# A change to a kernel

A Trainium2 kernel in raw Bass. Each change is traced through the code before it is run; then its result is given, and at the end why.

## The inputs

From the reference program:

~~~python
D_MODEL = 1024
BATCH = 1
SEQ = 512
DEPTH = 2
PLE_DIM = 256
HEAD_DIM = 64
N_Q_HEADS = 16
N_KV_HEADS = 4
Q_PER_KV = N_Q_HEADS // N_KV_HEADS
WINDOW = 128
BLOCK = 128
ROPE_THETA = 10000.0
ATT_Q = N_Q_HEADS * HEAD_DIM
ATT_KV = N_KV_HEADS * HEAD_DIM
RW_HEADS = 16
RW_HEAD = 64
RW_DIM = RW_HEADS * RW_HEAD
DECAY_RANK = 64
ICLR_RANK = 64
GATE_RANK = 160
RW_SHIFT_COLS = 3 * RW_DIM + DECAY_RANK + ICLR_RANK + GATE_RANK
D_IN = ATT_Q + 2 * ATT_KV + RW_SHIFT_COLS + 2 * D_MODEL
FFN_DIM = 2816
CONV_W = 3
NORM_EPS = 1e-6
GN_EPS = 64e-5
POOL_WINDOWS = (2, 4, 8, 16)
N_POOL_GROUPS = len(POOL_WINDOWS)
POOL_GROUP_DIM = D_MODEL // 8
POOL_DIM = N_POOL_GROUPS * POOL_GROUP_DIM
N_HEADS = D_MODEL // 128
QK_NOPE = 64
QK_ROPE = 32
V_DIM = 64
Q_LORA = 384
KV_LORA = 256
ATTN_DIM = N_HEADS * V_DIM
Q_BLOCK = 128
D_FF = 4 * D_MODEL
N_MOD = 6
EPS = 1e-6
IN_SPLITS = (POOL_DIM, Q_LORA, KV_LORA, QK_ROPE, D_MODEL, D_MODEL)
D_IN_2 = sum(IN_SPLITS)
def setup_inputs(seed=0):
    out = dict(first_inputs(seed))
    for name, value in second_inputs(seed + 1).items():
        if name != "x":
            out[name + "_2"] = value
    return out
def setup_inputs(seed=0):
    import zlib
    import numpy as np
    out = dict(_drawn_inputs(seed))
    spreads = {}
    factors = {'att_sinks': 4.512,
     'rw_gn_b': 5.179,
     'conv_b': 4.865,
     'ln1_g_2': 8.0,
     'ln2_g_2': 8.0,
     'b_ada_2': 6.409,
     'q_norm_g_2': 8.0,
     'w_uq_2': 5.505,
     'kv_norm_g_2': 8.0,
     'w_uk_2': 6.332,
     'pool_scale_2': 8.0,
     'final_g_2': 2.828}
    for name, (base, spread) in spreads.items():
        noise = np.random.default_rng([zlib.crc32(name.encode()), seed]).standard_normal(out[name].shape)
        drawn = base * np.exp(spread * noise) if base else spread * noise
        out[name] = __import__('jax').numpy.asarray(drawn.astype(out[name].dtype))
    for name, factor in factors.items():
        out[name] = (out[name] * factor).astype(out[name].dtype)
    return out
~~~

## The kernel

This version passes the check below. Parts that the changes do not touch are left out, as marked.

~~~python
from contextlib import ExitStack
import numpy as np
import concourse.bass as bass
from concourse import mybir
F32 = mybir.dt.float32
F32R = mybir.dt.float32r
I32 = mybir.dt.int32
ACT = mybir.ActivationFunctionType
ALU = mybir.AluOpType
AX = mybir.AxisListType
ADD, SUB, MUL, MAX = ALU.add, ALU.subtract, ALU.mult, ALU.max
P = 128
TOK = 512
BLK = 4
# ... lines 15 to 28 left out
PAIRS = 8
# ... lines 30 to 34 left out
LEVELS = 6
CB = 64
# ... lines 37 to 59 left out
for _name, _n in (("ident", 128), ("ones", 128), ("eps6", 1), ("epsgn", 1), ("freq1", 1), ("bd", 128), ("bdswap", 128), ("identc", CB), ("lvl", LEVELS * CB),
# ... lines 61 to 65 left out
class Steps:
    def __init__(self, *names, first=None):
        self.at = {n: i + 1 for i, n in enumerate(names)}
        self.first = {n: i + 1 for i, n in enumerate(first or names)}
        self.n = len(names)
        assert set(self.first) == set(self.at)
    def __call__(self, turn, name):
        return turn * self.n + self.at[name] if turn else self.first[name]
# ... lines 74 to 112 left out
def column_sums(pe, b, src, first, end):
    for c in range(BLK):
        for u in range(2):
            last = pe.matmul(b["ps"][half(u), b["norm_bank"], c:c + 1], src[:, c * P + 64 * u:c * P + 64 * u + 64],
                             b["c"]("ones")[:, 0:1], start=first and c == 0, stop=end, skip_group_check=True)
# ... lines 118 to 126 left out
        last = column_sums(pe, b, b["sq"][:, i % 2], False, i == KD - 1)
# ... lines 128 to 133 left out
        last = pe.transpose(b["rstd"][:, c * P:(c + 1) * P], rt[:, c:c + 1].broadcast_to([P, P]), b["c"]("ident"))
# ... lines 135 to 146 left out
def split_matmuls(pe, ps, left, right, n, start=True, stop=True):
    last = None
# ... lines 149 to 224 left out
def mods_pe(pe, s, b, g):
    pe.wait_ge(s["md_v"], ADA_K * ADA_N * (g + 1))
    for j in range(4):
        for u in range(2):
            last = pe.matmul(b["ps"][half(u), b["norm_bank"], 4 * g + j:4 * g + j + 1],
# ... lines 230 to 265 left out
ANGLE = Steps("float", "angle", "t0", "r0", "a0", "b0", "c0", "h0", "m0", "t1", "r1", "a1", "b1", "c1", "m1")
# ... lines 267 to 275 left out
            dve.tensor_copy(ang, pos).then_inc(step, 1)
            continue
        dve.wait_ge(step, at - 1)
        if x == "angle":
            dve.tensor_scalar(ang, ang, b["c"](freq), None, MUL).then_inc(step, 1)
        elif x[0] == "t":
            dve.tensor_scalar(turn, ang, float(1 / TWO_PI), 0.25 if x == "t0" else 0.0, MUL, ADD).then_inc(step, 1)
        elif x[0] == "r":
            dve.tensor_scalar(turn, turn, MAGIC, -MAGIC, ADD, ADD).then_inc(step, 1)
        elif x[0] == "a":
            if x == "a1":
                dve.wait_ge(s[name + "_sin"], 1)
            dve.scalar_tensor_tensor(out=red, in0=turn, scalar=-TURN1, in1=ang, op0=MUL, op1=ADD).then_inc(step, 1)
        elif x[0] in "bc":
            dve.scalar_tensor_tensor(out=red, in0=turn, scalar=-(TURN2 if x[0] == "b" else TURN3), in1=red, op0=MUL, op1=ADD) \
                .then_inc(step, 1)
        elif x == "h0":
            dve.tensor_scalar(red, red, float(np.pi / 2), None, ADD).then_inc(step, 1)
        else:
            dve.tensor_scalar(red, red, 3.1415925, -3.1415925, ALU.min, MAX).then_inc(step, 1)
def angle_sine(act, s, b, name, i, dst):
    act.wait_ge(s[name + "_step"], ANGLE(0, f"m{i}"))
    act.activation(dst, b["tab_" + name][:, 3], ACT.Sin).then_inc(s[name + "_sin"], 1)
GEMM = Steps("r", "k", "g", "w", "a", "v", first=("k", "r", "g", "w", "a", "v"))
EV = Steps("r", "k", "g", "w", "a", "v", first=("k", "r", "w", "a", "g", "v"))
MIX = Steps("dr", "r", "dk", "k", "dv", "v", first=("dk", "k", "dr", "r", "dv", "v"))
PREP_V = Steps("c0", "c1", "c2", "c3", "cm", "fe", "cx", "kkr", "big", "rn", "kk", "b", "na", "nr", "kf", "ks", "rk",
               first=("kkr", "c0", "c1", "c2", "c3", "cm", "fe", "cx", "big", "rn", "kk", "b", "kf", "ks", "na", "nr", "rk"))
PREP_G = Steps("bt", "bh", "kt", "kh")
PREP_A = Steps("sqk", "en", "ep", "epx", "f", "rt", first=("sqk", "rt", "en", "ep", "epx", "f"))
SSQ_P = Steps("ssq", "rn")
FRONT_P = Steps("trA", "trB", "trK", "trV", *[f"T{i}" for i in range(8)])
FRONT_A = Steps("trA", "trB", "trK", "trV")
FRONT_V = Steps(*[f"T{i}" for i in range(8)])
INV_G = Steps("m00", "m01", *[f"m{l}{h}" for l in range(1, LEVELS) for h in range(2)])
INV_P = Steps("X00", "X01", *[f"{m}{l}{h}" for l in range(1, LEVELS) for m, h in
                              (("W", 0), ("W", 1), ("X", 0), ("T", 0), ("X", 1), ("T", 1))
                              if not (m == "X" and l == LEVELS - 1)])
INV_A = Steps("d00", "d01", "d10", "d11", "X00", "X01", *[f"W{l}{h}" for l in range(1, LEVELS) for h in range(2)])
INV_V = Steps("t00", "T00", "t01", "T01", *[f"{m}{l}{h}" for l in range(1, LEVELS) for h in range(2) for m in "XT"
# ... lines 316 to 322 stand in the diff
RWKV_SEMS = ["lo_hi", "lo_lo", "prep_g", "y_out", "lo_mm", "lo_z", "lo_d", "lo_mix", "lo_act", "gemm_p", "gemm_ev", "mix", "prep_v", "prep_a",
             "ssq_p", "front_p", "front_a", "front_v", "inv_g", "inv_p", "inv_a", "inv_v",
             "tail_p", "tail_a", "tail_v", "post_p", "post_a", "post_v"]
T_BANK = (6, 7, 0, 1, 4, 5, 2, 3)
TR_BANK = {"trA": 4, "trB": 5, "trK": 2, "trV": 3}
BANK_U, BANK_Z, BANK_RY, BANK_GV, BANK_M, BANK_N, BANK_S = 4, 2, 6, 6, 4, 5, {"S2": 2, "S3": 3}
G_BANK = {"r": 0, "k": 0, "v": 0, "g": 1, "w": 0, "a": 1}
START_BANK = {("g", 0, "k"): 3, ("g", 0, "g"): 4, ("g", 0, "w"): 5, ("g", 0, "a"): 7, ("g", 0, "r"): 0, ("g", 0, "v"): 1,
              ("ssq", 0): 2, ("rn", 0): 2, ("g", 1, "k"): 1}
FILL = {(PAIRS - 2, "r"): 0, (PAIRS - 2, "k"): 1, (PAIRS - 1, "v"): 2, (PAIRS - 1, "r"): 3, (PAIRS - 1, "k"): 4}
QEARLY = 6
def shared_order():
    order = [("lo", i) for i in range(3)]
    order += [("g", 0, x) for x in "krgwav"] + [("ssq", 0), ("rn", 0), ("g", 1, "r"), ("g", 1, "k")]
    for p in range(PAIRS):
        order += [("f", p, "T2"), ("f", p, "T3")]
        if p + 1 < PAIRS:
            order += [("g", p + 1, x) for x in "gwav"]
        else:
            order += [("q", FILL[p, "v"])]
        if p:
            order += [("post", p - 1, "bonus")]
        order += [("g", p + 2, "r") if p + 2 < PAIRS else ("q", FILL[p, "r"])]
        if p:
            order += [("post", p - 1, "mean")]
        if p + 1 < PAIRS:
            order += [("ssq", p + 1)]
        order += [("g", p + 2, "k") if p + 2 < PAIRS else ("q", FILL[p, "k"])]
        if p:
            order += [("post", p - 1, "var")]
        if p + 1 < PAIRS:
            order += [("rn", p + 1)]
        if p:
            order += [("post", p - 1, "rr")]
        order += [("t", p, "Y")]
    order += [("post", PAIRS - 1, x) for x in POST_P.at] + [("q", QEARLY - 1)]
    banks, before, last = {}, {}, {}
    for key in order:
        if key[0] == "lo":
            bank = key[1]
# ... lines 363 to 373 left out
        last[bank] = key
    return banks, before
SHARED, BEFORE = shared_order()
def freed_count(s, key):
# ... lines 378 to 389 left out
    if key[0] == "t":
        return s["tail_v"], TAIL_V(key[1], "Y")
# ... lines 392 to 394 left out
    return s["post_v"], POST_V(p, {"bonus": "bv", "mean": "d", "rr": "yl"}[x])
# ... lines 396 to 401 left out
def half(h):
    return slice(64 * h, 64 * h + 64)
def vhalf(h):
    return slice(64 - 64 * h, 128 - 64 * h)
def block(c):
    return slice(CB * c, CB * c + CB)
def rwkv_gemm_pe(pe, s, b, ring, p, x, part=0, parts=1):
    if part == 0:
        ring.held = ring.take(pe)
        claim(pe, s, b, "g", p, x)
    n = KD // parts
    high, low = columns_of(ring.held, KD)
    at = n * part
    last = split_matmuls(pe, rwkv_bank(b, "g", p, x), (lambda k: high(at + k), lambda k: low(at + k)),
                         tiles_of(b["hh"][:, at:at + n], b["hl"][:, at:at + n]), n, start=part == 0, stop=part == parts - 1)
    if part == parts - 1:
        last.then_inc(s["gemm_p"], 1)
def early_query_pe(pe, s, b, ring, i, part=0, parts=1):
    if part == 0:
        ring.held = ring.take(pe)
        claim(pe, s, b, "q", i)
    n = KD // parts
    high, low = columns_of(ring.held, KD)
    at = n * part
    last = split_matmuls(pe, rwkv_bank(b, "q", i), (lambda k: high(at + k), lambda k: low(at + k)),
                         tiles_of(b["hh"][:, at:at + n], b["hl"][:, at:at + n]), n, start=part == 0, stop=part == parts - 1)
    if part == parts - 1:
        last.then_inc(s["qkv_p"], 1)
def early_query_act(act, s, b, i):
    act.wait_ge(s["qkv_p"], i + 1)
    act.activation(b["qz"][:, i], rwkv_bank(b, "q", i), ACT.Copy).then_inc(s["q_z"], 1)
# ... lines 433 to 437 left out
        ps = claim(pe, s, b, "g", p, y)
        split_matmuls(pe, ps, columns_of(w, n, at=j * P), tiles_of(b["loh"][:, first:3], b["lol"][:, first:3]), n) \
            .then_inc(s["gemm_p"], 1)
def head_sums(pe, ps, src, b):
    for c in range(BLK):
        for u in range(2):
            last = pe.matmul(ps[half(u), 2 * c:2 * c + 2], src[:, c * P + 64 * u:c * P + 64 * u + 64], b["c"]("bd")[:, 0:P:64],
# ... lines 445 to 448 left out
        last = pe.transpose(ps[:, c * P:(c + 1) * P], wide[:, c * P:(c + 1) * P], b["c"]("ident"))
# ... lines 450 to 455 left out
    ps = claim(pe, s, b, "ssq", p)
# ... lines 457 to 459 left out
    ps = claim(pe, s, b, "rn", p)
    pe.wait_ge(s["prep_v"], PREP_V(p, "rn"))
    head_spread(pe, ps, b["sqk"], b).then_inc(s["ssq_p"], 1)
def rwkv_turn_pe(pe, s, b, p, x):
    q = p % 2
    src, step = {"trA": (b["ar"][:, q, :, 0], "na"), "trB": (b["bh"], "bh"), "trK": (b["kh"], "kh"), "trV": (b["v"][:, q], "v")}[x]
    if x == "trA":
# ... lines 467 to 469 left out
        if p:
            pe.wait_ge(s["tail_v"], TAIL_V(p - 1, "M21"))
    elif x == "trV":
        pe.wait_ge(s["mix"], MIX(p, "v"))
        if p:
            pe.wait_ge(s["tail_v"], TAIL_V(p - 1, "S3"))
    else:
        pe.wait_ge(s["prep_g"], PREP_G(p, step))
        if p:
            pe.wait_ge(*((s["tail_a"], TAIL_A(p - 1, "N1")) if x == "trB" else (s["tail_v"], TAIL_V(p - 1, "S2"))))
    ps = b["ps"][:, TR_BANK[x]]
    for c in range(BLK):
        blk = src[:, c] if x == "trA" else src[:, c * P:(c + 1) * P]
        last = pe.transpose(ps[:, c * P:(c + 1) * P], blk, b["c"]("ident"))
    last.then_inc(s["front_p"], 1)
def rwkv_front_pe(pe, s, b, p):
    q = p % 2
    pe.wait_ge(s["prep_v"], PREP_V(p, "nr"))
    if p:
        pe.wait_ge(s["tail_v"], TAIL_V(p - 1, "YL1"))
    for m, left in enumerate((b["bt"], b["kt"])):
        pe.wait_ge(s["prep_g"], PREP_G(p, ("bt", "kt")[m]))
        for cc in range(2):
# ... lines 493 to 498 left out
            for c in (2 * cc, 2 * cc + 1):
                for h in range(2):
                    last = pe.matmul(b["ps"][:, T_BANK[i + h], (c % 2) * 256:(c % 2) * 256 + 256],
                                     left[half(h), c * P:(c + 1) * P], b["ar"][half(h), q, c].rearrange("p a t -> p (a t)"),
# ... lines 503 to 505 left out
def rwkv_gv_pe(pe, s, b, p):
    pe.wait_ge(s["front_v"], FRONT_V(p, "T7"))
    ps = b["ps"][:, BANK_GV]
    for h in range(2):
        for c in range(BLK):
            for u in range(2):
                last = pe.matmul(ps[half(u), (2 * c + h) * 64:(2 * c + h) * 64 + 64], b["TK"][:, h, c, 0, half(u)],
                                 b["Vt"][:, c, vhalf(h)], start=True, stop=True)
    last.then_inc(s["tail_p"], 1)
def rwkv_inv_pe(pe, s, b, p, amid, between):
    def into(u, bank, c, left, right):
        return pe.matmul(b["ps"][half(u), bank, block(c)], left[:, block(c)], right[:, block(c)], start=True, stop=True)
    for h in range(2):
        pe.wait_ge(s["inv_v"], INV_V(p, f"T0{h}"))
        for c in range(BLK):
            for u in range(2):
                last = pe.matmul(b["ps"][half(1 - u), 4 + h, block(c)], b["XT"][half(u), h, block(c)], b["c"]("identc")[half(u)],
                                 start=True, stop=True)
        last.then_inc(s["inv_p"], 1)
    for l in range(1, LEVELS):
        for h in range(2):
            pe.wait_ge(s["inv_g"], INV_G(p, f"m{l}{h}"))
            if l > 1:
                pe.wait_ge(s["inv_v"], INV_V(p, f"X{l - 1}{h}"))
            else:
                pe.wait_ge(s["inv_a"], INV_A(p, f"X0{h}"))
            for c in range(BLK):
                for u in range(2):
                    last = into(u, 2 + h, c, b["TM"][half(1 - u), h, l % 2], b["X"][half(1 - u), h])
            last.then_inc(s["inv_p"], 1)
        amid(l)
        for h in range(2):
            pe.wait_ge(s["inv_a"], INV_A(p, f"W{l}{h}"))
            if l > 1:
                pe.wait_ge(s["inv_v"], INV_V(p, f"T{l - 1}{h}"))
            for c in range(BLK):
                if l < LEVELS - 1:
                    for u in range(2):
                        last = into(1 - u, 4 + h, c, b["XT"][half(u), h], b["Wc"][half(u), h])
                    if c == BLK - 1:
                        last.then_inc(s["inv_p"], 1)
                for u in range(2):
                    last = into(u, 6 + h, c, b["Wc"][half(u), h], b["XT"][half(u), h])
            last.then_inc(s["inv_p"], 1)
        between(l)
def rwkv_tail_pe(pe, s, b, ring, p):
    def ahead(part):
        if p + 2 < PAIRS:
# ... lines 554 to 581 stand in the diff
        for h in range(2):
            last = pe.matmul(ps[half(h), c * P + 64 * h:c * P + 64 * h + 64], b["Wm"][:, h, c, half(h)], b["Bt"][:, c, half(h)],
                             start=True, stop=True)
    last.then_inc(s["tail_p"], 1)
    ps = b["ps"][:, BANK_N]
    for c in range(3):
        into = [ps[half(h), c * P + 64 - 64 * h:c * P + 128 - 64 * h] for h in range(2)]
        for h in range(2):
            pe.matmul(into[h], b["Bt"][:, c, half(h)], b["Wm"][:, h, c, vhalf(h)], start=True, stop=False, skip_group_check=True)
        for h in range(2):
            last = pe.matmul(into[h], b["Kt"][:, c, half(h)], b["Vt"][:, c, vhalf(h)], start=False, stop=True,
                             skip_group_check=True)
    last.then_inc(s["tail_p"], 1)
    for h in range(2):
        for c in range(BLK):
            pe.matmul(b["ps"][:, BANK_RY + h, c * P:(c + 1) * P], b["Wm"][:, h, c], b["TB"][:, h, c, 1], start=c == 0, stop=False,
                      skip_group_check=True)
    for c in range(BLK):
        for h in range(2):
            last = pe.matmul(b["ps"][vhalf(h), BANK_RY + h, c * P:(c + 1) * P], b["Vt"][:, c, vhalf(h)], b["TK"][:, h, c, 1],
                             start=False, stop=True, skip_group_check=True)
            if c == BLK - 1:
                last.then_inc(s["tail_p"], 1)
    for c, x in ((1, "S2"), (2, "S3")):
        if c == 1:
            pe.wait_ge(s["tail_a"], TAIL_A(p, "N1"))
            pe.wait_ge(s["tail_v"], TAIL_V(p, "M21"))
# ... lines 609 to 615 stand in the diff
    ps = claim(pe, s, b, "t", p, "Y")
    pe.wait_ge(s["tail_v"], TAIL_V(p, "S3"))
    for c in (1, 2, 3):
        last = pe.matmul(ps[:, c * P:(c + 1) * P], b["N"][:, c - 1], b["RY"][:, c * P:(c + 1) * P], start=True, stop=True)
    last.then_inc(s["tail_p"], 1)
    if p + 1 < PAIRS:
        rwkv_turn_pe(pe, s, b, p + 1, "trV")
def rwkv_post_pe(pe, s, b, p, x):
    ps = claim(pe, s, b, "post", p, x)
    if x == "bonus":
        pe.wait_ge(s["prep_v"], PREP_V(p, "rk"))
        last = pe.matmul(ps, b["c"]("bdswap"), b["rk"][:, p % 2], start=True, stop=True)
    elif x == "mean":
        pe.wait_ge(s["tail_v"], TAIL_V(p, "Y"))
        last = pe.matmul(ps, b["c"]("bd"), b["y"][:], start=True, stop=True)
    elif x == "var":
        pe.wait_ge(s["post_a"], POST_A(p, "sq"))
        last = head_sums(pe, ps, b["ysq"], b)
    else:
        pe.wait_ge(s["post_v"], POST_V(p, "rw"))
        last = head_spread(pe, ps, b["ysq"], b)
    last.then_inc(s["post_p"], 1)
def unit1(p, x):
    return 3 + 4 * p + ("rkLv" if p else "krLv").index(x)
def rwkv_ev_act(act, s, b, p, names):
    for x in names:
        act.wait_ge(s["gemm_p"], GEMM(p, x))
        if x == "g":
            if p >= 3:
                act.wait_ge(s["post_v"], POST_V(p - 3, "og"))
            act.activation(b["gS"][:, p % 3], rwkv_bank(b, "g", p, "g"), ACT.Copy).then_inc(s["gemm_ev"], 1)
        elif x in "wa":
            dst, bias = {"w": (b["wS"], "w0"), "a": (b["aS"], "a0")}[x]
            if p:
                act.wait_ge(s["prep_v"], PREP_V(p - 1, "kf"))
            act.activation(dst[:], rwkv_bank(b, "g", p, x), ACT.Sigmoid, bias=b["p"](bias, p)).then_inc(s["gemm_ev"], 1)
        else:
            j = "rkv".index(x)
            if p:
                act.wait_ge(s["mix"], MIX(p - 1, x))
            act.activation(b["zp"][:, j, 1:TOK + 1], rwkv_bank(b, "g", p, x), ACT.Copy).then_inc(s["gemm_ev"], 1)
def rwkv_prep_act(act, s, b, p):
# ... lines 658 to 662 left out
    if p == 0:
        rwkv_ev_act(act, s, b, 0, "wag")
        rwkv_root_act(act, s, b, 0)
        act.wait_ge(s["prep_v"], PREP_V(0, "cx"))
    for dst, src, k in ((b["en"], b["cm"], DECAY), (b["cm"], b["cm"], -DECAY), (b["cum"], b["cum"], -DECAY)):
        act.activation(dst[:], src[:], ACT.Exp, scale=k).then_inc(s["prep_a"], 1)
    act.activation(b["f"][:, p % 2], b["fe"][:], ACT.Exp, scale=-DECAY).then_inc(s["prep_a"], 1)
def rwkv_root_act(act, s, b, p):
    act.wait_ge(s["ssq_p"], SSQ_P(p, "ssq"))
    act.activation(b["rtc"][:], rwkv_bank(b, "ssq", p)[:, 0:2 * BLK], ACT.Sqrt).then_inc(s["prep_a"], 1)
def rwkv_front_act(act, s, b, p, x):
    act.wait_ge(s["front_p"], FRONT_P(p, x))
    ps = b["ps"][:, TR_BANK[x]]
    if x == "trA":
        ag = b["AG"][:].rearrange("t c h n -> t c (h n)").rearrange("t c (x n) -> t c x n", n=64)[:, :, 0:4:3]
        act.activation(ag, ps.rearrange("t (c h n) -> t c h n", c=BLK, h=2), ACT.Copy).then_inc(s["front_a"], 1)
    else:
        dst = {"trB": b["Bt"], "trK": b["Kt"], "trV": b["Vt"]}[x]
        act.activation(dst[:].rearrange("t c n -> t (c n)"), ps, ACT.Copy).then_inc(s["front_a"], 1)
def rwkv_diagonal_act(act, s, b, p):
    for h in range(2):
        act.wait_ge(s["front_v"], FRONT_V(p, f"T{2 + h}"))
        if p:
            act.wait_ge(s["inv_g"], INV_G(p - 1, f"m{LEVELS - 1}{h}"))
        for u in range(2):
            act.activation(blocks(b["TD"][half(1 - u), h]), b["TB"][half(u), h, :, 0, block(u)], ACT.Copy).then_inc(s["inv_a"], 1)
def rwkv_inv_act(act, s, b, p, between):
    for h in range(2):
        act.wait_ge(s["inv_p"], INV_P(p, f"X0{h}"))
        act.activation(b["X"][:, h], b["ps"][:, 4 + h, 0:BLK * CB], ACT.Copy).then_inc(s["inv_a"], 1)
    for l in range(1, LEVELS):
        for h in range(2):
            act.wait_ge(s["inv_p"], INV_P(p, f"W{l}{h}"))
            if l > 1:
                act.wait_ge(s["inv_p"], INV_P(p, f"T{l - 1}{h}"))
            act.activation(b["Wc"][:, h], b["ps"][:, 2 + h, 0:BLK * CB], ACT.Copy).then_inc(s["inv_a"], 1)
        between(l)
def rwkv_gv_act(act, s, b, p):
    act.wait_ge(s["tail_p"], TAIL_P(p, "GV"))
    gv = b["AG"][:].rearrange("t c h n -> t c (h n)").rearrange("t c (x n) -> t c x n", n=64)[:, :, 1:3]
    act.activation(gv, b["ps"][:, BANK_GV].rearrange("t (c h n) -> t c h n", c=BLK, h=2), ACT.Copy).then_inc(s["tail_a"], 1)
def rwkv_tail_act(act, s, b, high, p):
    wm = b["Wm"][:].rearrange("t h c n -> t h (c n)")
    for x, dst, bank, u in (("U", wm, BANK_U, 0), ("Z", b["Zs"], BANK_Z, 1), ("L", wm, BANK_U, 1)):
# ... lines 707 to 712 stand in the diff
        act.activation(b["N"][half(h), 0:3, vhalf(h)], ps[half(h), 0:3, vhalf(h)], ACT.Copy).then_inc(s["tail_a"], 1)
    if p + 1 < PAIRS:
        rwkv_front_act(act, s, b, p + 1, "trA")
        rwkv_front_act(act, s, b, p + 1, "trB")
    if p + 2 < PAIRS:
        rwkv_ev_act(act, s, b, p + 2, "k")
    else:
        early_query_act(act, s, b, FILL[p, "k"])
    if p + 1 < PAIRS:
        rwkv_front_act(act, s, b, p + 1, "trK")
    high.upto(act, unit1(p + 2, "v") + 1)
    if p + 1 < PAIRS:
        rwkv_front_act(act, s, b, p + 1, "trV")
def rwkv_post_act(act, s, b, p):
    act.wait_ge(s["post_v"], POST_V(p, "d"))
    if p:
        act.wait_ge(s["y_out"], 32 * p)
    act.activation(b["ysq"], b["dd"], ACT.Square).then_inc(s["post_a"], 1)
def rwkv_root2_act(act, s, b, p):
    act.wait_ge(s["post_p"], POST_P(p, "var"))
    act.activation(b["sdc"][:], rwkv_bank(b, "post", p, "var")[:, 0:2 * BLK], ACT.Sqrt, scale=1.0 / 64, bias=b["c"]("epsgn")) \
        .then_inc(s["post_a"], 1)
def rwkv_mix_dve(dve, s, b, p, names="rkv"):
    dst = {"r": b["r"][:], "k": b["k"][:], "v": b["v"][:, p % 2]}
    for x in names:
        j = "rkv".index(x)
        step = b["dz"][:, 2 if p == 0 and x == "r" else j]
        dve.wait_ge(s["gemm_ev"], EV(p, x))
        if p and j < 2:
            dve.wait_ge(s["prep_g"], PREP_G(p - 1, ("bt", "kt")[j]))
        if p == 0 and x == "v":
            dve.wait_ge(s["mix"], MIX(0, "r"))
        dve.tensor_tensor(step, b["zp"][:, j, 0:TOK], b["zp"][:, j, 1:TOK + 1], SUB).then_inc(s["mix"], 1)
        dve.wait_ge(s["mix"], MIX(p, "d" + x))
        dve.scalar_tensor_tensor(out=dst[x], in0=step, scalar=b["p"]("mu", 3 + 8 * j + p),
                                 in1=b["zp"][:, j, 1:TOK + 1], op0=MUL, op1=ADD).then_inc(s["mix"], 1)
def chunks(ap):
    return ap.rearrange("p (c t) -> p c t", t=P)
def spread(col):
    return col.broadcast_to([P, BLK, P])
# ... lines 753 to 814 left out
def rwkv_prep4_dve(dve, s, b, p):
    dve.wait_ge(s["prep_v"], PREP_V(p, "ks"))
    if p >= 2:
        dve.wait_ge(s["post_v"], POST_V(p - 2, "o"))
    dve.scalar_tensor_tensor(out=b["rk"][:, p % 2], in0=b["r"][:], scalar=b["p"]("rk", p), in1=b["dz"][:, 1], op0=MUL, op1=MUL) \
        .then_inc(s["prep_v"], 1)
def rwkv_front_dve(dve, s, b, p):
    mask = b["c"]("tmask").rearrange("j (x t) -> j x t", x=1).broadcast_to([P, 2, 256])
    for i in range(8):
        m, cc, h = i // 4, i // 2 % 2, i % 2
        dve.wait_ge(s["front_p"], FRONT_P(p, f"T{i}"))
        dst = (b["TB"], b["TK"])[m][:, h, 2 * cc:2 * cc + 2].rearrange("j c a t -> j c (a t)")
        dve.tensor_tensor(dst, b["ps"][:, T_BANK[i]].rearrange("j (c x) -> j c x", c=2), mask, MUL) \
            .then_inc(s["front_v"], 1)
def blocks(ap):
    return ap.rearrange("p (c t) -> p c t", t=CB)
def rwkv_inv_pool(pool, s, b, p, between):
    lvl = b["c"]("lvl").rearrange("j (l x t) -> j l x t", l=LEVELS, x=1)
    for l in range(LEVELS):
        for h in range(2):
            if l == 0:
                pool.wait_ge(s["inv_a"], INV_A(p, f"d{h}1"))
            else:
                if l >= 2:
                    pool.wait_ge(s["inv_p"], INV_P(p, f"W{l - 2}{h}") if l > 2 else INV_P(p, f"X0{h}"))
            pool.tensor_tensor(blocks(b["TM"][:, h, l % 2]), blocks(b["TD"][:, h]), lvl[:, l].broadcast_to([P, BLK, CB]), MUL)                 .then_inc(s["inv_g"], 1)
        between(l)
def rwkv_inv_dve(dve, s, b, p, between):
    ident = b["c"]("identc").rearrange("j (x t) -> j x t", x=1).broadcast_to([P, BLK, CB])
    for h in range(2):
        dve.wait_ge(s["inv_g"], INV_G(p, f"m0{h}"))
        for u in range(2):
            dve.tensor_tensor(blocks(b["XT"][half(u), h]), blocks(b["TM"][half(1 - u), h, 0]), ident[half(1 - u)], ADD) \
                .then_inc(s["inv_v"], 1)
    between(0)
    for l in range(1, LEVELS):
        for h in range(2):
            if l < LEVELS - 1:
                dve.wait_ge(s["inv_p"], INV_P(p, f"X{l}{h}"))
                dve.tensor_tensor(b["X"][:, h], b["X"][:, h], b["ps"][:, 4 + h, 0:BLK * CB], ADD).then_inc(s["inv_v"], 1)
            dve.wait_ge(s["inv_p"], INV_P(p, f"T{l}{h}"))
            dve.tensor_tensor(b["XT"][:, h], b["XT"][:, h], b["ps"][:, 6 + h, 0:BLK * CB], ADD).then_inc(s["inv_v"], 1)
        between(l)
def rwkv_tail_dve(dve, s, b, p):
    def state(c, x):
        dve.wait_ge(s["tail_p"], TAIL_P(p, x))
        dve.tensor_tensor(b["N"][:, c], b["N"][:, c], b["ps"][:, BANK_S[x], 0:P], ADD).then_inc(s["tail_v"], 1)
    q = p % 2
    dve.wait_ge(s["tail_p"], TAIL_P(p, "M"))
    ps = b["ps"][:, BANK_M]
    for c in (1, 2):
        for h in range(2):
            cols = slice(c * P + 64 * h, c * P + 64 * h + 64)
            dve.scalar_tensor_tensor(out=b["M"][half(h), c - 1, half(h)], in0=b["c"]("ident")[half(h), half(h)],
                                     scalar=b["f"][half(h), q, c:c + 1], in1=ps[half(h), cols], op0=MUL, op1=ADD) \
                .then_inc(s["tail_v"], 1)
    for h in range(2):
# ... lines 872 to 886 stand in the diff
    dve.tensor_tensor(b["rk"][:, p % 2], rwkv_bank(b, "post", p, "bonus"), b["v"][:, p % 2], MUL).then_inc(s["post_v"], 1)
def rwkv_mean_dve(dve, s, b, p):
    dve.wait_ge(s["post_p"], POST_P(p, "mean"))
    dve.wait_ge(s["tail_v"], TAIL_V(p, "Y"))
    dve.scalar_tensor_tensor(out=b["dd"], in0=rwkv_bank(b, "post", p, "mean"), scalar=-1.0 / 64, in1=b["y"][:],
                             op0=MUL, op1=ADD).then_inc(s["post_v"], 1)
def rwkv_rr_dve(dve, s, b, p):
    dve.wait_ge(s["post_a"], POST_A(p, "sd"))
    dve.reciprocal(b["sdc"][:], b["sdc"][:]).then_inc(s["post_v"], 1)
    dve.wait_ge(s["post_v"], POST_V(p, "rr"))
    dve.tensor_copy(per_head(b["ysq"]), widened(b["sdc"])).then_inc(s["post_v"], 1)
def rwkv_out_dve(dve, s, b, p):
    done = lambda x: dve.wait_ge(s["post_v"], POST_V(p, x))
    dve.wait_ge(s["post_p"], POST_P(p, "rr"))
    done("d")
    ps = rwkv_bank(b, "post", p, "rr")
    dve.tensor_tensor(ps, b["dd"], ps, MUL).then_inc(s["post_v"], 1)
    done("yn")
    dve.tensor_scalar(ps, ps, b["p"]("gnw", p), b["p"]("gnb", p), MUL, ADD).then_inc(s["post_v"], 1)
    done("ya")
    dve.tensor_tensor(ps, ps, b["rk"][:, p % 2], ADD).then_inc(s["post_v"], 1)
def rwkv_out2_dve(dve, s, b, p):
    done = lambda x: dve.wait_ge(s["post_v"], POST_V(p, x))
    done("o")
    ps = rwkv_bank(b, "post", p, "rr")
    dve.tensor_tensor(ps, ps, b["gS"][:, p % 3], MUL).then_inc(s["post_v"], 1)
    done("og")
    if p:
        dve.wait_ge(s["y_out"], 32 * p)
    dve.tensor_copy(b["yh"][:], ps).then_inc(s["post_v"], 1)
    done("yh")
    dve.tensor_tensor(b["yl"][:], ps, b["yh"][:].bitcast(F32), SUB).then_inc(s["post_v"], 1)
def rwkv_store_act(act, s, b, p):
    act.wait_ge(s["post_v"], POST_V(p, "yl"))
    act.dma_start(b["park_yh"][p], b["yh"][:].bitcast(F32)).then_inc(s["y_out"], 16)
    act.dma_start(b["park_yl"][p], b["yl"][:].bitcast(F32)).then_inc(s["y_out"], 16)
def rwkv_pe(pe, s, b, ring):
    pair = [ring.take(pe) for _ in range(2)]
    split_pair(pe, s["h1_lo"], [claim(pe, s, b, "lo", i) for i in range(2)], pair, b, s["lo_mm"])
    w = ring.take(pe)
    split_product(pe, claim(pe, s, b, "lo", 2), w, b).then_inc(s["lo_mm"], 1)
    rwkv_gemm_pe(pe, s, b, ring, 0, "k")
    rwkv_gemm_pe(pe, s, b, ring, 0, "r")
    rwkv_lora_pe(pe, s, b, ring, 0)
    rwkv_gemm_pe(pe, s, b, ring, 0, "v", 0, 4)
    rwkv_ssq_pe(pe, s, b, 0)
    for part in range(1, 4):
        rwkv_gemm_pe(pe, s, b, ring, 0, "v", part, 4)
    rwkv_rn_pe(pe, s, b, 0)
    rwkv_gemm_pe(pe, s, b, ring, 1, "r")
    rwkv_gemm_pe(pe, s, b, ring, 1, "k")
    for x in TR_BANK:
        rwkv_turn_pe(pe, s, b, 0, x)
    for p in range(PAIRS):
        rwkv_front_pe(pe, s, b, p)
        if p + 1 < PAIRS:
            rwkv_lora_pe(pe, s, b, ring, p + 1)
            rwkv_gemm_pe(pe, s, b, ring, p + 1, "v")
        else:
            early_query_pe(pe, s, b, ring, FILL[p, "v"])
        rwkv_gv_pe(pe, s, b, p)
        def amid(l):
            if p and l == 4:
                rwkv_post_pe(pe, s, b, p - 1, "var")
        def between(l):
            if p and l <= 2:
                rwkv_post_pe(pe, s, b, p - 1, ("bonus", "mean")[l - 1])
            if p + 1 < PAIRS and l == 3:
                rwkv_ssq_pe(pe, s, b, p + 1)
            if p + 1 < PAIRS and l == 4:
# ... lines 957 to 972 stand in the diff
    rwkv_post_pe(pe, s, b, PAIRS - 1, "mean")
    early_query_pe(pe, s, b, ring, QEARLY - 1, 0, 2)
    rwkv_post_pe(pe, s, b, PAIRS - 1, "var")
    early_query_pe(pe, s, b, ring, QEARLY - 1, 1, 2)
    rwkv_post_pe(pe, s, b, PAIRS - 1, "rr")
def rwkv_act(act, s, b, high):
    def low_rank(i):
        act.wait_ge(s["lo_mm"], i + 1)
        act.activation(b["zp"][:, i, 1:TOK + 1], b["ps"][:, i], ACT.Copy).then_inc(s["lo_z"], 1)
    def bent(i, rows, func):
        act.wait_ge(s["lo_mix"], i + 1)
        act.activation(b["lo"][rows, i], b["lo"][rows, i], func).then_inc(s["lo_act"], 1)
    def low_high(i):
        act.wait_ge(s["lo_act"], i + 1)
        act.activation(b["loh"][:, i], b["lo"][:, i], ACT.Copy).then_inc(s["lo_hi"], 1)
    low_rank(0)
    low_rank(1)
    high.upto(act, 5)
    bent(0, slice(0, 64), ACT.Tanh)
    bent(1, slice(0, P), ACT.Sigmoid)
    low_high(0)
    low_high(1)
    low_rank(2)
    high.upto(act, 6)
    bent(2, slice(0, P), ACT.Sigmoid)
    low_high(2)
    rwkv_ev_act(act, s, b, 0, "k")
    high.upto(act, 7)
    rwkv_ev_act(act, s, b, 0, "r")
    high.upto(act, 8)
    rwkv_prep_act(act, s, b, 0)
    high.upto(act, 9)
    rwkv_ev_act(act, s, b, 0, "v")
    high.upto(act, unit1(1, "L") + 1)
    rwkv_ev_act(act, s, b, 1, "r")
    high.upto(act, unit1(1, "v") + 1)
    rwkv_ev_act(act, s, b, 1, "k")
    for x in TR_BANK:
        rwkv_front_act(act, s, b, 0, x)
    for p in range(PAIRS):
        if p + 1 < PAIRS:
            table_act(act, b, f"pair{p}", ACT.Sigmoid)
        rwkv_diagonal_act(act, s, b, p)
        if p + 1 < PAIRS:
            rwkv_ev_act(act, s, b, p + 1, "gwa")
        high.upto(act, unit1(p + 2, "r") + 1)
        if p + 1 < PAIRS:
            rwkv_ev_act(act, s, b, p + 1, "v")
        else:
            early_query_act(act, s, b, FILL[p, "v"])
        rwkv_gv_act(act, s, b, p)
        def between(l):
            if l == 1:
                high.upto(act, unit1(p + 2, "k") + 1)
# ... lines 1027 to 1036 stand in the diff
                if p + 1 < PAIRS:
                    rwkv_root_act(act, s, b, p + 1)
            if l == 4 and p:
                rwkv_root2_act(act, s, b, p - 1)
            if l == 5:
                high.upto(act, unit1(p + 2, "L") + 1)
        rwkv_inv_act(act, s, b, p, between)
        rwkv_tail_act(act, s, b, high, p)
        if p:
            rwkv_store_act(act, s, b, p - 1)
    rwkv_post_act(act, s, b, PAIRS - 1)
    rwkv_root2_act(act, s, b, PAIRS - 1)
    early_query_act(act, s, b, QEARLY - 1)
    rwkv_store_act(act, s, b, PAIRS - 1)
def rwkv_dve(dve, s, b):
    def mixed(i):
        dve.wait_ge(s["lo_z"], i + 1)
        dve.tensor_tensor(b["dz"][:, i], b["zp"][:, i, 0:TOK], b["zp"][:, i, 1:TOK + 1], SUB).then_inc(s["lo_d"], 1)
        dve.wait_ge(s["lo_d"], i + 1)
        dve.scalar_tensor_tensor(out=b["lo"][:, i], in0=b["dz"][:, i], scalar=b["p"]("mu", i),
                                 in1=b["zp"][:, i, 1:TOK + 1], op0=MUL, op1=ADD).then_inc(s["lo_mix"], 1)
    def low(i):
        dve.wait_ge(s["lo_hi"], i + 1)
        dve.tensor_tensor(b["lol"][:, i], b["lo"][:, i], b["loh"][:, i].bitcast(F32), SUB).then_inc(s["lo_lo"], 1)
    mixed(0)
    mixed(1)
    low(0)
    low(1)
    mixed(2)
    low(2)
    rwkv_mix_dve(dve, s, b, 0, "k")
    rwkv_kk_dve(dve, s, b, 0)
    rwkv_mix_dve(dve, s, b, 0, "r")
    rwkv_scan_dve(dve, s, b, 0)
    rwkv_prep1_dve(dve, s, b, 0)
    rwkv_rn_dve(dve, s, b, 0)
    rwkv_prep2_dve(dve, s, b, 0)
    rwkv_prep3_dve(dve, s, b, 0)
    rwkv_turned_dve(dve, s, b, 0)
    rwkv_mix_dve(dve, s, b, 0, "v")
# ... lines 1077 to 1132 left out
def rwkv_buffers(ctx, nc, b):
# ... lines 1134 to 1147 left out
    sb("yl", TOK, dt=F32R)
# ... lines 1149 to 1153 left out
    sb("AG", BLK, 2, P)
    sb("TB", 2, BLK, 2, P)
    sb("TK", 2, BLK, 2, P)
    sb("Wm", 2, BLK, P)
# ... lines 1158 to 1161 left out
    b["ysq"], b["dd"] = b["yl"][:].bitcast(F32), b["y"][:]
    b["RY"] = b["sqk"]
    b["lo"] = b["ar"][:].rearrange("p q c a t -> p (q c a t)").rearrange("p (i t) -> p i t", t=TOK)
ROPE_V = Steps("t1", "t2", "q")
SOFT_V = Steps("m0", *[f"a{n}{h}" for n in range(4) for h in range(2)], "mx", "ml", "ng", "sk")
NORMP_V = Steps("den", "rd", "pn")
SOFT_A = Steps(*[f"e{i}" for i in range(8)], "es")
# ... lines 1169 to 1171 left out
def attention_pe(pe, s, b, ring):
# ... lines 1173 to 1178 left out
    for i in range(QEARLY, 10):
# ... lines 1180 to 1182 left out
        if i == 9:
            pe.wait_ge(s["post_v"], POST_V(PAIRS - 1, "yl"))
# ... lines 1185 to 1199 left out
    def scores(m):
        for nn in range(2):
            for n in (2 * nn, 2 * nn + 1):
                for h in range(2):
# ... lines 1204 to 1206 left out
                    last = pe.matmul(b["ps"][:, 2 * h + nn, n % 2 * 256 + lo:n % 2 * 256 + 256],
                                     b["qk"][half(h), m, n * P:(n + 1) * P],
                                     b["qk"][half(h), 8 + m // 4, (n - 1) * P + lo:(n + 1) * P], start=True, stop=True)
# ... lines 1210 to 1213 left out
    for m in range(PAIRS):
# ... lines 1215 to 1228 left out
        for n in range(BLK):
            pe.wait_ge(s["pt_a"], 4 * m + n + 1)
            kbs = (0, 1) if n else (1,)
            for kb in kbs:
                for h in range(2):
                    kv = 2 * (m // 4) + h
                    last = pe.matmul(b["ps"][half(h), 6 + m % 2, n * P:(n + 1) * P],
# ... lines 1236 to 1337 left out
MIX_P = Steps("ga0", "ga1", "gb0", "gb1", "ya0", "ya1", "yb0", "yb1")
MIX_A = Steps("ga0", "ga1", "gb0", "gb1")
MIX_V = Steps("a0", "a1", "b0", "b1", "m0", "m1")
# ... lines 1341 to 1393 left out
        last = split_matmuls(pe, ps, columns_of(w, 1, at=k * P), tiles_of(b["hh"][:, k:k + 1], b["hl"][:, k:k + 1]), 1,
                             start=k == 0, stop=k == KD - 1)
# ... lines 1396 to 1399 left out
        for ps, w in zip(banks, units):
# ... lines 1401 to 1404 left out
def project_pe(pe, s, b, ring, done, copied, ready, name, later=None):
# ... lines 1406 to 1417 left out
def copy_act(act, b, mm, copied, dst, high, first, after, n=8, func=ACT.Copy):
# ... lines 1419 to 1434 left out
UP_A = Steps("ca", "cb")
UP_V = Steps("a1", "a2", "b1", "b2")
# ... lines 1437 to 1439 left out
    def add(key, n=1):
# ... lines 1441 to 1472 left out
    split_matmuls(pe, b["ps"][:, down_bank(i, tiles)], columns_of(w, n), right, n).then_inc(s["dn_p"], 1)
# ... lines 1474 to 1514 left out
            last = split_matmuls(pe, b["ps"][:, down_bank(i, tiles)], left, right, end - first, start=first == 0, stop=end == n)
# ... lines 1516 to 1552 left out
    ps = b["ps"][:, down_bank(i, FT)]
# ... lines 1554 to 1619 left out
def first_block(nc, b, stream, stream_after, ple, ada, positions):
# ... lines 1621 to 1626 left out
    with ExitStack() as ctx:
# ... lines 1628 to 1666 left out
        for layer in range(LAYERS):
            enter_layer(b, layer, stream[layer], stream[layer + 1] if layer + 1 < LAYERS else stream_after[0])
            with nc.Block() as block:
                @block.sync
                def _(sp):
# ... lines 1672 to 1674 left out
                    sp.wait_ge(s["tail_p"], TAIL_P(PAIRS - 1, "L1"))
# ... lines 1676 to 1693 left out
                @block.gpsimd
# ... lines 1695 to 1711 left out
                @block.tensor
# ... lines 1713 to 1734 left out
                        split_matmuls(pe, b["ps"][:, m % 4], columns_of(w, 2, width=512, j=m % 4 * P), tiles_of(b["ph"], b["pl"]), 2) \
# ... lines 1736 to 1741 left out
                @block.scalar
# ... lines 1743 to 1789 left out
                @block.vector
# ... lines 1791 to 1819 left out
Q_V = Steps("t1", "t2", "q0", "q1", "q2", "q3")
SOFT2_V = Steps(*[f"a{n}" for n in range(4)], *[f"x{n}" for n in range(4)], "ng")
NORM2_V = Steps("rd", "p0", "p1", "p2", "p3")
# ... lines 1823 to 1845 left out
def second_pe(pe, s, b):
    ring = Ring(s, b)
# ... lines 1848 to 1903 left out
        split_matmuls(pe, b["ps"][:, 4 + t % 2], left, tiles_of(*right), KVT).then_inc(s["uv_p"], 1)
# ... lines 1905 to 1910 left out
    for h in range(H2):
# ... lines 1912 to 1923 left out
        for n in range(BLK):
            pe.wait_ge(s["pt_a"], 4 * h + n + 1)
            for j in range(n + 1):
                last = pe.matmul(b["ps"][half(h % 2), 6 + h // 2 % 2, n * P:(n + 1) * P], b["vtok2"][:, j, h * VD:(h + 1) * VD],
# ... lines 1928 to 1961 left out
                    split_matmuls(pe, b["ps"][:, 4 + g], columns_of(w, 1, at=g * P), tiles_of(b["poolh"][:, g:g + 1], b["pooll"][:, g:g + 1]), 1) \
# ... lines 1963 to 1975 left out
def second_act(act, s, b, freed):
# ... lines 1977 to 2007 left out
    for i in range(10):
        high.around(act, Q_UNIT[i])
        act.wait_ge(s["q_p"], i + 1)
        ps = b["ps"][:, Q_BANK[i]]
        if i < 2:
            act.activation(b["zr2"][:, i], ps, ACT.Copy).then_inc(s["uq_z"], 1)
        else:
            dst, h = (b["qh"], 2 * (i - 2)) if i < 6 else (b["kh2"], 2 * (i - 6))
            for u in range(2):
                act.activation(dst[0:NOPE, h + u], ps[half(u)], ACT.Copy).then_inc(s["uq_z"], 1)
# ... lines 2018 to 2233 left out
def second_block(nc, b, stream):
    names = ["tab_in", "zeroed", "n1_sp"] + norms("n2", "nq", "nk", "nx") + HEAD_SEMS
    with ExitStack() as ctx:
# ... lines 2237 to 2277 left out
        for layer in range(LAYERS):
            enter_layer(b, layer, stream[layer], stream[layer + 1] if layer + 1 < LAYERS else None)
            with nc.Block() as block:
                @block.sync
# ... lines 2282 to 2287 left out
                @block.gpsimd
# ... lines 2289 to 2291 left out
                @block.tensor
                def _(pe):
                    second_pe(pe, s, b)
                @block.scalar
                def _(act):
                    second_act(act, s, b, freed)
                @block.vector
# ... lines 2299 to 2302 left out
def final_norm(nc, b, out):
    with ExitStack() as ctx:
        s, every = semaphores(ctx, nc, ["n1_sp", "y_done", "out_done"])
        b["hT"] = ctx.enter_context(nc.sbuf_tensor("hT_f", [P, KD, TOK], F32))
        with nc.Block() as block:
            @block.tensor
            def _(pe):
                norm_spread_pe(pe, s, b, "n1")
            @block.vector
# ... lines 2312 to 2314 left out
            @block.sync
# ... lines 2316 to 2343 left out
    last = np.zeros((L, P, KD, P), np.float32)
# ... lines 2345 to 2390 left out
    last = np.zeros((L, P, KD, P), np.float32)
# ... lines 2392 to 2415 left out
def constants():
# ... lines 2417 to 2424 left out
    row, col = i[:, None] % CB, i[None, :CB]
    c["identc"] = row == col
    for l in range(LEVELS):
# ... lines 2428 to 2457 left out
def prologue(nc, b, x, const, final_gain, cond, positions, units, params, params2):
    with ExitStack() as ctx:
# ... lines 2460 to 2464 left out
        with nc.Block() as block:
            @block.sync
# ... lines 2467 to 2479 left out
            @block.tensor
# ... lines 2481 to 2484 left out
            @block.scalar
# ... lines 2486 to 2503 left out
            @block.gpsimd
# ... lines 2505 to 2508 left out
            @block.vector
# ... lines 2510 to 2514 left out
def shared_buffers(ctx, nc):
# ... lines 2516 to 2518 left out
    with ExitStack() as c:
        for name, *shape in (("TM", 2, 2, BLK * CB), ("X", 2, BLK * CB), ("XT", 2, BLK * CB), ("Wc", 2, BLK * CB), ("Zs", 2, TOK), ("TD", 2, BLK * CB)):
# ... lines 2521 to 2532 left out
    b["ps"] = ctx.enter_context(nc.psum_tensor("ps", [P, 8, TOK], F32))
# ... lines 2534 to 2545 left out
def kernel(**inputs):
# ... lines 2547 to 2549 left out
    data = {"x": np.ascontiguousarray(a["x"][0].T), "const": constants(), "pos1": a["positions"], "pos2": a["positions_2"],
# ... lines 2551 to 2557 left out
    return np.ascontiguousarray(got.T)[None]
~~~

## The check

Each version is built for the chip and then run in the instruction-level simulator with its race detector on. The run must end, and the outputs must be finite and agree with the reference within bounds. A version can fail by a data race, a semaphore race, a deadlock, NaN or inf, wrong values, a read of memory that it has not written, or a refusal by the build. The simulator fills memory that was never written with NaN and refuses most reads of bytes that still belong to an earlier tile.

## Change 1, to the kernel above

~~~diff
--- before.py
+++ after.py
@@ -316,7 +316,7 @@
                               if not (m == "X" and l == LEVELS - 1)])
 TAIL_P = Steps("GV", "U0", "U1", "Z0", "Z1", "L0", "L1", "M", "N", "RY0", "RY1", "S2", "S3", "Y")
 TAIL_A = Steps("GV", "U0", "U1", "Z0", "Z1", "L0", "L1", "N0", "N1")
-TAIL_V = Steps("M10", "M11", "M20", "M21", "RY0", "YL0", "RY1", "S2", "YL1", "S3", "Y")
+TAIL_V = Steps("M10", "M11", "M20", "M21", "RY0", "S2", "RY1", "S3", "YL0", "YL1", "Y")
 POST_P = Steps("bonus", "mean", "var", "rr")
 POST_A = Steps("sq", "sd")
 POST_V = Steps("bv", "d", "rr", "rw", "yn", "ya", "o", "og", "yh", "yl")
@@ -554,28 +554,45 @@
             rwkv_gemm_pe(pe, s, b, ring, p + 2, "k", part, 4)
         else:
             early_query_pe(pe, s, b, ring, FILL[p, "k"], part, 4)
-    for h in range(2):
-        if h == 0:
-            pe.wait_ge(s["tail_a"], TAIL_A(p, "GV"))
-        pe.wait_ge(s["inv_v"], INV_V(p, f"T{LEVELS - 1}{h}"))
-        for c in range(BLK):
-            for u in range(2):
-                last = pe.matmul(b["ps"][half(u), BANK_U + h, c * P:(c + 1) * P], b["XT"][half(u), h, block(c)],
-                                 b["AG"][half(u), c, h], start=c == 0, stop=u == 0, skip_group_check=True)
-        last.then_inc(s["tail_p"], 1)
-    for h in range(2):
-        pe.wait_ge(s["tail_a"], TAIL_A(p, f"U{h}"))
-        for c in range(BLK):
-            last = pe.matmul(b["ps"][half(1), BANK_Z + h, c * P:(c + 1) * P], b["TB"][half(0), h, c, 0, CB:P],
-                             b["Wm"][half(0), h, c], start=True, stop=True)
-        last.then_inc(s["tail_p"], 1)
-    for h in range(2):
-        pe.wait_ge(s["tail_a"], TAIL_A(p, f"Z{h}"))
-        for c in range(BLK):
-            last = pe.matmul(b["ps"][half(1), BANK_U + h, c * P:(c + 1) * P], b["XT"][half(1), h, block(c)],
-                             b["Zs"][half(1), h, c * P:(c + 1) * P], start=False, stop=True, skip_group_check=True)
-        last.then_inc(s["tail_p"], 1)
+    def u_part(h, c):
+        for u in range(2):
+            last = pe.matmul(b["ps"][half(u), BANK_U + h, c * P:(c + 1) * P], b["XT"][half(u), h, block(c)],
+                             b["AG"][half(u), c, h], start=c == 0, stop=u == 0, skip_group_check=True)
+        if c == BLK - 1:
+            last.then_inc(s["tail_p"], 1)
+    def z_part(h, c):
+        last = pe.matmul(b["ps"][half(1), BANK_Z + h, c * P:(c + 1) * P], b["TB"][half(0), h, c, 0, CB:P],
+                         b["Wm"][half(0), h, c], start=True, stop=True)
+        if c == BLK - 1:
+            last.then_inc(s["tail_p"], 1)
+    def l_part(h, c):
+        last = pe.matmul(b["ps"][half(1), BANK_U + h, c * P:(c + 1) * P], b["XT"][half(1), h, block(c)],
+                         b["Zs"][half(1), h, c * P:(c + 1) * P], start=False, stop=True, skip_group_check=True)
+        if c == BLK - 1:
+            last.then_inc(s["tail_p"], 1)
+    pe.wait_ge(s["tail_a"], TAIL_A(p, "GV"))
+    pe.wait_ge(s["inv_v"], INV_V(p, f"T{LEVELS - 1}0"))
+    for c in range(BLK):
+        u_part(0, c)
+    if p + 2 < PAIRS:
+        rwkv_gemm_pe(pe, s, b, ring, p + 2, "r", 3, 4)
+    else:
+        early_query_pe(pe, s, b, ring, FILL[p, "r"], 3, 4)
+    pe.wait_ge(s["inv_v"], INV_V(p, f"T{LEVELS - 1}1"))
+    pe.wait_ge(s["tail_a"], TAIL_A(p, "U0"))
+    for c in range(BLK):
+        u_part(1, c)
+        z_part(0, c)
+    ahead(0)
+    pe.wait_ge(s["tail_a"], TAIL_A(p, "Z0"))
+    for c in range(BLK):
+        z_part(1, c)
+        l_part(0, c)
     ahead(1)
+    pe.wait_ge(s["tail_a"], TAIL_A(p, "Z1"))
+    for c in range(BLK):
+        l_part(1, c)
+    ahead(2)
     pe.wait_ge(s["tail_a"], TAIL_A(p, "L1"))
     ps = b["ps"][:, BANK_M]
     for c in (1, 2):
@@ -609,7 +626,8 @@
         else:
             pe.wait_ge(s["tail_v"], TAIL_V(p, "S2"))
         pe.matmul(b["ps"][:, BANK_S[x], 0:P], b["M"][:, c - 1], b["N"][:, c - 1], start=True, stop=True).then_inc(s["tail_p"], 1)
-        ahead(c + 1)
+        if c == 2:
+            ahead(3)
         if p + 1 < PAIRS:
             for y in (("trA", "trB") if c == 1 else ("trK",)):
                 rwkv_turn_pe(pe, s, b, p + 1, y)
@@ -707,6 +725,11 @@
         for h in range(2):
             act.wait_ge(s["tail_p"], TAIL_P(p, f"{x}{h}"))
             act.activation(dst[half(u), h], b["ps"][half(u), bank + h], ACT.Copy).then_inc(s["tail_a"], 1)
+            if x == "U" and h == 0:
+                if p + 2 < PAIRS:
+                    rwkv_ev_act(act, s, b, p + 2, "r")
+                else:
+                    early_query_act(act, s, b, FILL[p, "r"])
     act.wait_ge(s["tail_p"], TAIL_P(p, "N"))
     for h in range(2):
         ps = b["ps"][:, BANK_N].rearrange("k (c v) -> k c v", v=P)
@@ -872,15 +895,15 @@
         dve.wait_ge(s["tail_p"], TAIL_P(p, f"RY{h}"))
         ps = b["ps"][:, BANK_RY + h]
         dve.tensor_tensor(chunks(b["RY"][half(h)]), chunks(ps[half(h)]), b["ar"][half(h), q, :, 1], ADD).then_inc(s["tail_v"], 1)
-        if h == 0 and p:
-            dve.wait_ge(s["post_v"], POST_V(p - 1, "yl"))
-        if h:
-            state(1, "S2")
-        dve.tensor_copy(b["y"][vhalf(h)], ps[vhalf(h)]).then_inc(s["tail_v"], 1)
-    state(2, "S3")
+        state(h + 1, f"S{h + 2}")
+    if p:
+        dve.wait_ge(s["post_v"], POST_V(p - 1, "yl"))
+    for h in range(2):
+        dve.tensor_copy(b["y"][vhalf(h)], b["ps"][vhalf(h), BANK_RY + h]).then_inc(s["tail_v"], 1)
     if p + 1 < PAIRS:
         rwkv_prep4_dve(dve, s, b, p + 1)
     dve.wait_ge(s["tail_p"], TAIL_P(p, "Y"))
+    dve.wait_ge(s["tail_v"], TAIL_V(p, "YL1"))
     dve.tensor_tensor(b["y"][:, P:TOK], b["y"][:, P:TOK], rwkv_bank(b, "t", p, "Y")[:, P:TOK], ADD).then_inc(s["tail_v"], 1)
 def rwkv_bonus_dve(dve, s, b, p):
     dve.wait_ge(s["post_p"], POST_P(p, "bonus"))
@@ -957,16 +980,11 @@
                 rwkv_rn_pe(pe, s, b, p + 1)
             if p and l == 5:
                 rwkv_post_pe(pe, s, b, p - 1, "rr")
-            if l <= 2:
+            if l <= 3:
                 if p + 2 < PAIRS:
-                    rwkv_gemm_pe(pe, s, b, ring, p + 2, "r", l - 1, 2)
+                    rwkv_gemm_pe(pe, s, b, ring, p + 2, "r", l - 1, 4)
                 else:
-                    early_query_pe(pe, s, b, ring, FILL[p, "r"], l - 1, 2)
-            if l == 3:
-                if p + 2 < PAIRS:
-                    rwkv_gemm_pe(pe, s, b, ring, p + 2, "k", 0, 4)
-                else:
-                    early_query_pe(pe, s, b, ring, FILL[p, "k"], 0, 4)
+                    early_query_pe(pe, s, b, ring, FILL[p, "r"], l - 1, 4)
         rwkv_inv_pe(pe, s, b, p, amid, between)
         rwkv_tail_pe(pe, s, b, ring, p)
     rwkv_post_pe(pe, s, b, PAIRS - 1, "bonus")
@@ -1027,10 +1045,6 @@
             if l == 2:
                 if p + 1 < PAIRS:
                     rwkv_prep_act(act, s, b, p + 1)
-                if p + 2 < PAIRS:
-                    rwkv_ev_act(act, s, b, p + 2, "r")
-                else:
-                    early_query_act(act, s, b, FILL[p, "r"])
             if l == 3:
                 if p:
                     rwkv_post_act(act, s, b, p - 1)
~~~

### Trace

1. Hunks in order.
- `TAIL_V` is renumbered: S2 goes from 8 to 6, S3 from 10 to 8, YL0 from 6 to 9, YL1 from 9 to 10; RY0, RY1 and Y keep 5, 7 and 11.
- `rwkv_tail_pe`: the U/Z/L matmuls (banks 4/5, 2/3, 4/5) are interleaved. Part 3 of "r" enters after U0, and `ahead` runs with 0, 1 and 2.
- S2/S3 loop: only `ahead(3)` remains, at c == 2.
- `rwkv_tail_act`: evacuation of "r" (or a query unit) goes between U0 and U1.
- `rwkv_tail_dve`: S2 and S3 are computed before the two `y` copies, and a wait on YL1 precedes Y.
- `rwkv_pe` `between`: "r" in quarters at l = 1, 2, 3; the first "k" quarter is gone.
- `rwkv_act` `between`: evacuation of "r" at l == 2 is gone.

2. Do the PE increments still follow `TAIL_P`: GV, U0, U1, Z0, Z1, L0, L1? The loop over c increments only at c = 3. U0 comes alone; in the next loop `u_part(1,3)` gives U1 and then `z_part(0,3)` gives Z0; next `z_part(1,3)` gives Z1 and `l_part(0,3)` gives L0; then L1. With p = 0 the sequence is 1 to 7, as named. The nesting preserves the numbering.

3. Do the operands have their waits? `z_part(0,c)` reads `Wm[half(0),0]` after the wait on TAIL_A U0. `z_part(1,c)` reads `Wm[half(0),1]`, written by U1; its wait is Z0, and `TAIL_A` puts U1 before Z0 on one in-order engine. `l_part(0)` reads `Zs[half(1),0]` after Z0; `l_part(1)` after Z1. The explicit U1 wait is gone, but Z0 covers it.

4. Banks, with ACT reading while PE writes. U0 evacuation reads bank 4 while PE runs "r", then bank 5 and bank 2. U1 evacuation reads bank 5 half 0 while PE may be in `z_part(0,3)`, bank 2, then "k". Before bank 4 is written again by `l_part(0)`, Z0 has been waited for. Z1 evacuation reads bank 3 against `l_part(0,3)` in bank 4; L0 reads bank 4 against `l_part(1)` in bank 5. Bank 3's earlier reader, the W copy, precedes Z0 on ACT. No pair meets in one bank.

5. Accumulation bits. `u_part` has `start=c == 0` per half, so the bits of bank 4+h are cleared at its first column block, and U finishes all four blocks before any `l_part` of the same h adds. The interleaved matmuls use other banks. The Trainium skill limits the clearing to the bank and quadrants written, so sums survive.

6. Are all quarters issued once? KD = 8 gives n = 2. "r": parts 0, 1, 2 at l = 1, 2, 3, and 3 in the tail. "k": 0, 1, 2 in the tail and 3 at c == 2. `ring.held` is replaced at k's part 0, after r's part 3. For p = 6 these are queries 0 and 1, for p = 7 queries 3 and 4; `qkv_p` still rises in order.

7. Does "r" holding its bank until the tail block the PE? It spans mean, ssq, var, rn and rr. If one of those used its bank, its `claim` would wait for an evacuation that comes only in the tail. The assignment lines in `shared_order` are omitted. The printed `G_BANK` puts r, k, v and w in bank 0; in the old code k was open from l = 3 into the tail across var, rn, rr and Y, so those four had to be outside k's bank, which points to bank 1 for the small sums. Mean likewise lay inside r's old span. For ssq, between r and k, the deciding line is unseen. No printed line shows a conflict.

8. `shared_order` still lists k before var, while the PE now claims it after rr. With r and k in bank 0 and the small products in bank 1, the order within each bank is unchanged: k follows r, var follows ssq. The swap is across banks.

9. Can `ahead(0)` wait in a cycle? Its claim needs "r" evacuated. ACT does U0, waits for `GEMM(p + 2, "r")`, and copies; PE raised that before reaching `ahead(0)`, and ACT's `MIX(p + 1, "r")` belongs to the pair being prepared. ACT's U1 comes after, and PE raises U1 without needing it. No cycle.

10. `gemm_ev` order on ACT: g, w, a, v of p+1, then r of p+2 (tail), then k of p+2. `EV` for a later turn is r, k, g, w, a, v, so r stays ahead of k.

11. Weight ring: `high.upto(act, unit1(p + 2, "L") + 1)` at l == 5 now runs before "r" is consumed. Even if it needed r's slot, PE reaches r part 3 with only GV and T50, which depend on W5 copies made before `between(5)`. The ring's depth is omitted. The opening sequence (upto 5 after the second product, 6 after the third, 7 after k) fits three slots, which also clears it. The ring's low-part work is unseen.

12. DVE numbering: M10 to M21 (1 to 4), RY0 5, S2 6, RY1 7, S3 8, YL0 9, YL1 10, Y 11. The code increments exactly so.

13. Which waits weakened? S3 no longer implies YL1. `trV` waits S3 for bank 3 only; Y waits S3 for N and for RY0/RY1, both earlier. `trK` waits S2 for bank 2, read by then. The next `rwkv_front_pe`, which overwrites banks 6 and 7, waits YL1, still after both copies. The write of `y` by Y follows the new wait on YL1. Overwriting `y` still waits POST_V yl of the previous pair. Hidden users of S2 or S3 cannot be read.

14. Could DVE S2 before RY1 deadlock? PE issues RY0, RY1, S2; its S2 needs N1 and M21 only. S3 needs S2. All advance.

15. Forecast: no fault follows from printed lines. The riskiest access is "r" held open in its shared bank through l = 3 to 5 and into the tail; `G_BANK` with r and k both 0, plus the new evacuation after U0, closes it as far as shown. The residual risk is a deadlock through the omitted bank or ring lines.

Verdict before the run: it passes the check (chance of passing: 82 in 100).

### Result

The version passed the check. It also gave the right result on a Trainium2 chip.

## Why change 1 passed

A near version failed with a data race:

~~~text
RaceCondition: Single-core race (core 0)
READ(y) without proper synchronization with prior op WRITE(y) which is DVE instruction #125, but this READ is only synchronized with DVE instructions through #124.
Prior Instruction I-12318 : DVE TensorCopy out=[dt.float32@y_set+32768:[[512, 64], [1, 512]]] in=[dt.float32@ps_set+265216:[[4096, 64], [1, 512]]]  update:S[tail_v]++1
Current Instruction I-12323 : DVE TensorTensor wait:S[tail_p]>=14 out=[dt.float32@y_set+128:[[512, 128], [1, 384]]] in=[dt.float32@y_set+128:[[512, 128], [1, 384]], dt.float32@ps_set+640:[[4096, 128], [1, 384]]] op=AluOpType.add  update:S[tail_v]++1
~~~

From that version to this one:

~~~diff
--- before.py
+++ after.py
@@ -904,4 +904,5 @@
         rwkv_prep4_dve(dve, s, b, p + 1)
     dve.wait_ge(s["tail_p"], TAIL_P(p, "Y"))
+    dve.wait_ge(s["tail_v"], TAIL_V(p, "YL1"))
     dve.tensor_tensor(b["y"][:, P:TOK], b["y"][:, P:TOK], rwkv_bank(b, "t", p, "Y")[:, P:TOK], ADD).then_inc(s["tail_v"], 1)
 def rwkv_bonus_dve(dve, s, b, p):
~~~

The easiest place to break was `y`. The old DVE order was RY0, YL0, RY1, S2, YL1, S3. The PE issues Y only after `pe.wait_ge(s["tail_v"], TAIL_V(p, "S3"))`, then 10, so meeting `TAIL_P(p, "Y")` also proved both `y` copies complete. The change puts S3 at 8, before YL0 (9) and YL1 (10), so that chain no longer proves either `y` copy.

The near version lacks one line, `dve.wait_ge(s["tail_v"], TAIL_V(p, "YL1"))`. Its message names the pair. I-12318 writes `y` from element 32768 = 64 × 512, that is partitions 64 to 127, and reads PSUM at 265216 = 64 × 4096 + 6 × 512, bank 6. That is the h = 0 copy, YL0. I-12323 is the final add, with `wait:S[tail_p]>=14`, which is Y at p = 0. Waiting for count 10 covers YL0 and YL1.

The deciding rule comes from the message: program order on DVE does not synchronize a read with an earlier write. The Trainium skill agrees that a same-engine read-after-write needs ordering, though it measured one intervening DVE op as removing the stale read. For p below 7 `rwkv_prep4_dve` lies between, so harm on a chip is unclear; no chip run of the near version is shown.

The trace in hindsight. The forecast was right. Step 13 decided it: "S3 no longer implies YL1", and Y "follows the new wait on YL1". Step 15 nevertheless ranked the open "r" bank as riskiest.

Step 4 is false in "while PE runs "r", then bank 5 and bank 2": `pe.wait_ge(s["tail_a"], TAIL_A(p, "U0"))` precedes those matmuls, so only "r" can overlap the U0 copy.

Step 7 is false in "across var, rn, rr and Y": in the old code `ahead(3)` ended k before `claim(pe, s, b, "t", p, "Y")`, so k was open across three, and nothing follows for Y's bank.

Step 11 is false in "with only GV and T50": for p above 0 the PE also passes the "rr" product in `between(5)`, which waits for `POST_V(p - 1, "rw")`. That count needs the ACT square root of `between(4)`, which ACT runs before its l == 5 call, so no cycle follows.

Steps 7 and 8 infer banks, and step 11 the ring depth, that only left-out lines set. The pass settles that no checked deadlock or race arose there, but does not confirm those inferences.

To carry over. When a DVE step is moved ahead of others in a counted sequence, check every later access that was ordered through its count by way of another engine; here Y needed its own wait on YL1 once S3 preceded the `y` copies.
